# A change to a kernel

A Trainium2 kernel in raw Bass for eight cores. Each change is traced through the code before it is run; then its result is given, and at the end why.

## The inputs

From the reference program:

~~~python
D_MODEL = 1024
BATCH = 1
SEQ = 1024
DEPTH = 1
CHUNK = 64
CONV_DIM = 512
CONV_GROUPS = 8
CONV_WIDTH = 31
N_HEADS = 8
N_KV_HEADS = 2
HEAD_DIM = 64
GQA = N_HEADS // N_KV_HEADS
Q_DIM = N_HEADS * HEAD_DIM
KV_DIM = N_KV_HEADS * HEAD_DIM
MIX_DIM = CONV_DIM + Q_DIM
IN_DIM = 2 * CONV_DIM + Q_DIM + 2 * KV_DIM
WINDOW = 128
WINDOW_CHUNKS = WINDOW // CHUNK
BAND = WINDOW_CHUNKS * CHUNK
D_FF = 2816
N_SUB = 3
RES_WEIGHTS = (0.5, 1.0, 0.5)
EPS = 1e-6
NEG_INF = -1e30
kernel_name = "hymba_conformer_swa_sink_alibi_macaron"
_drawn_inputs = setup_inputs
def setup_inputs(seed: int = 0) -> dict:
    key = jax.random.key(seed)
    ks = jax.random.split(key, 20)
    f32 = jnp.float32
    def nrm(k, shape, fan_in):
        return jax.random.normal(k, shape, f32) * (fan_in ** -0.5)
    return {
        "x": jax.random.normal(ks[0], (BATCH, SEQ, D_MODEL), f32),
        "c": jax.random.normal(ks[1], (BATCH, D_MODEL), f32),
        "ada_w": nrm(ks[2], (DEPTH, D_MODEL, 3 * N_SUB * D_MODEL), D_MODEL),
        "ada_b": 0.01 * jax.random.normal(ks[3], (DEPTH, 3 * N_SUB * D_MODEL), f32),
        "norm_pre": 1.0 + 0.01 * jax.random.normal(ks[4], (DEPTH, N_SUB, D_MODEL), f32),
        "norm_post": 1.0 + 0.01 * jax.random.normal(ks[5], (DEPTH, N_SUB, D_MODEL), f32),
        "ffn1_w_gate": nrm(ks[6], (DEPTH, D_MODEL, D_FF), D_MODEL),
        "ffn1_w_up": nrm(ks[7], (DEPTH, D_MODEL, D_FF), D_MODEL),
        "ffn1_w_down": nrm(ks[8], (DEPTH, D_FF, D_MODEL), D_FF),
        "ffn2_w_gate": nrm(ks[9], (DEPTH, D_MODEL, D_FF), D_MODEL),
        "ffn2_w_up": nrm(ks[10], (DEPTH, D_MODEL, D_FF), D_MODEL),
        "ffn2_w_down": nrm(ks[11], (DEPTH, D_FF, D_MODEL), D_FF),
        "mix_w_in": nrm(ks[12], (DEPTH, D_MODEL, IN_DIM), D_MODEL),
        "conv_w": nrm(ks[13], (DEPTH, CONV_WIDTH, 1, CONV_DIM), CONV_WIDTH),
        "conv_b": 0.01 * jax.random.normal(ks[14], (DEPTH, CONV_DIM), f32),
        "conv_ln_g": 1.0 + 0.01 * jax.random.normal(ks[15], (DEPTH, CONV_DIM), f32),
        "conv_ln_b": 0.01 * jax.random.normal(ks[16], (DEPTH, CONV_DIM), f32),
        "attn_sinks": jax.random.normal(ks[17], (DEPTH, N_HEADS), f32),
        "mix_w_out": nrm(ks[18], (DEPTH, MIX_DIM, D_MODEL), MIX_DIM),
    }
def setup_inputs(seed=0):
    import zlib
    import numpy as np
    out = dict(_drawn_inputs(seed))
    spreads = {}
    factors = {'ada_b': 4.024,
     'norm_pre': 7.872,
     'norm_post': 8.0,
     'conv_b': 64.0,
     'conv_ln_g': 64.0,
     'conv_ln_b': 64.0,
     'attn_sinks': 8.0}
    for name, (base, spread) in spreads.items():
        noise = np.random.default_rng([zlib.crc32(name.encode()), seed]).standard_normal(out[name].shape)
        drawn = base * np.exp(spread * noise) if base else spread * noise
        out[name] = __import__('jax').numpy.asarray(drawn.astype(out[name].dtype))
    for name, factor in factors.items():
        out[name] = (out[name] * factor).astype(out[name].dtype)
    return out
~~~

## The kernel

This version passes the check below. Parts that the changes do not touch are left out, as marked.

~~~python
import numpy as np
import concourse.bass as bass
import concourse.mybir as mybir
from contextlib import ExitStack
from concourse.bass_utils import run_bass_kernel_spmd
F32, F32R = mybir.dt.float32, mybir.dt.float32r
ALU, ACT, AX = mybir.AluOpType, mybir.ActivationFunctionType, mybir.AxisListType
N_CORES = 8
P = 128
SEQ, D = 1024, 1024
KT = D // P
OWN = SEQ // N_CORES
CH = 64
HALO = CH
# ... lines 15 to 17 left out
CONV, TAPS = 512, 31
CT = CONV // P
NH, HD = 8, 64
EPS = 1e-6
RES = (0.5, 1.0, 0.5)
NEG = -1e30
NM = 9
BLK = 2048
RAW = 8
WS = 5
TOK = (HALO + OWN, HALO + OWN, OWN)
ADAB, NPRE, NPOST = 0, NM * KT, NM * KT + 3 * KT
# ... lines 30 to 34 left out
NCOLS = CCOL + KT
TILES = [(t, j) for j in range(CT) for t in "ba"] + [("k", 0), ("v", 0)] + [("q", g) for g in range(4)]
NT = len(TILES)
# ... lines 38 to 44 stand in the diff
def spread(blocks, steps):
    return [[b for n, b in enumerate(blocks) if n * steps // len(blocks) == i] for i in range(steps)]
def unit_steps(f):
    todo = unit_blocks(0, f)
# ... lines 49 to 54 left out
def unit_blocks(w, f):
    if w:
        return [("g2", f + 1, half) for half in range(2) if f + 1 < NU] + [("dn", 1, f)]
    todo = []
    if f + 3 < NF + 2:
        todo += [("gu", f + 3) if f + 3 < NF else ("in", f + 3 - NF)]
    return todo if f else [("gu", 2)] + todo
# ... lines 62 to 64 left out
ADA2 = ada_blocks(6, 7)
ADA0 = ada_blocks(0, 1)
ADA1 = [[]] * ADA1_AT + spread(ada_blocks(2, 3, 4), NF - 3 - ADA1_AT) + [ADA2[:1], ADA2[1:2], []]
GATE1, GATE_2 = ada_blocks(5), ada_blocks(8)
MIX_SPLIT = [("in", n) for n in range(4, NT // 2)] + [("out", 0)]
# ... lines 70 to 88 stand in the diff
def build_program():
    nc = bass.Bass("TRN2", target_bir_lowering=False)
    def ext(name, shape, kind="ExternalInput"):
# ... lines 92 to 98 stand in the diff
    y_d = ext("y", [OWN, D], "ExternalOutput")
    ctx = ExitStack()
    def sb(name, shape, dt=F32):
        return ctx.enter_context(nc.sbuf_tensor(name, shape, dt))
    def sem(name):
        return ctx.enter_context(nc.semaphore(name))
    with ctx:
# ... lines 106 to 110 left out
        work = sb("work", [P, 3 * D])
        xn = work[:, 0:D]
        ybuf, sbuf_s = work[:, D:2 * D], work[:, 2 * D:3 * D]
        tapd = work[:, :].rearrange("p (n k) -> p n k", n=DIAGS)
# ... lines 115 to 121 stand in the diff
        th, sg, a_f = sb("th", [P, 2 * P]), sb("sg", [P, 2 * P]), sb("a_f", [P, 2 * P])
        hf_buf = sb("hf_buf", [P, 2 * 2 * TOK[0]])
        hf = hf_buf[:, :].rearrange("p (n t) -> p n t", n=2)
        tB = sb("tB", [P, 2, TOK[0]])
# ... lines 126 to 134 left out
        ident, ones, fold = sb("ident", [P, P]), sb("ones", [P, P]), sb("fold", [P, HALO])
        cols = sb("cols_sb", [P, NCOLS])
        modacc, modcol = sb("modacc", [P, NM, KT]), sb("modcol", [P, NM, KT])
# ... lines 138 to 146 left out
        pgu = ctx.enter_context(nc.psum_tensor("pgu", [P, 4 * 512], F32))
        py = ctx.enter_context(nc.psum_tensor("py", [P, D], F32))
        ph = ctx.enter_context(nc.psum_tensor("ph", [P, D], F32))
# ... lines 150 to 153 left out
        T = TOK[0]
# ... lines 155 to 161 left out
        tap_col = cols[:, TAPC:TAPC + TAPS * CT].rearrange("p (t c) -> p t c", c=CT)
        convb_col = cols[:, CONVB:CONVB + CT]
        sink_col, valid = cols[:, SINK:SINK + NH], cols[:, VALID:VALID + 1]
# ... lines 165 to 177 stand in the diff
        t_mm, h_hi_r, h_lo_r = sem("t_mm"), sem("h_hi_r"), sem("h_lo_r")
        gate_mm, up_mm, g2_mm, down_mm = sem("gate_mm"), sem("up_mm"), sem("g2_mm"), sem("down_mm")
        halo_mm, py_mm = sem("halo_mm"), sem("py_mm")
        half_r, mean0_r = sem("half_r"), sem("mean0_r")
        gB_r, uB_r, th_r = sem("gB_r"), sem("uB_r"), sem("th_r")
        g_sum, sg_r, u_sum, a_r = sem("g_sum"), sem("sg_r"), sem("u_sum"), sem("a_r")
        th2_r, sg2_r, a2_r, a2_mm, act2_hi_r, act2_lo_r = (
            sem("th2_r"), sem("sg2_r"), sem("a2_r"), sem("a2_mm"), sem("act2_hi_r"), sem("act2_lo_r"))
        gdiag_r, gb_mm, gb_r = sem("gdiag_r"), sem("gb_mm"), sem("gb_r")
        yh_r, fold_mm = sem("yh_r"), sem("fold_mm")
# ... lines 188 to 194 stand in the diff
        pT_mm, pTa_r, pTv_r, o_mm = sem("pT_mm"), sem("pTa_r"), sem("pTv_r"), sem("o_mm")
        o_hi_r, o_lo_r = sem("o_hi_r"), sem("o_lo_r")
        mean_mm, cen_r, sq_r, var_mm = sem("mean_mm"), sem("cen_r"), sem("sq_r"), sem("var_mm")
        lroot_r, yn_r, lth_r, lf_r, c_hi_r, c_lo_r = sem("lroot_r"), sem("yn_r"), sem("lth_r"), sem("lf_r"), sem("c_hi_r"), sem("c_lo_r")
        out_mm, laf_r = sem("out_mm"), sem("laf_r")
        act_self, dve_self, pool_self = sem("act_self"), sem("dve_self"), sem("pool_self")
        class Chain:
            def __init__(self, eng, s):
                self.eng, self.s, self.n = eng, s, 0
            def __call__(self, ins):
                self.n += 1
                ins.then_inc(self.s, 1)
                self.eng.wait_ge(self.s, self.n)
            def mark(self, ins):
                self.n += 1
                ins.then_inc(self.s, 1)
# ... lines 211 to 217 left out
        def raw_at(b):
            n = AT[b]
            return raw[:, n % RAW, :], raw_in[n % RAW], 16 * (n // RAW + 1)
# ... lines 221 to 232 left out
        def split_at(b):
            return WN[b] + 1 + min(WN[b] + 1, len(HALVED))
# ... lines 235 to 241 stand in the diff
        @block.sync
# ... lines 243 to 256 stand in the diff
                            sp.wait_ge(ada_used, 2 * (DVE_ADAS.index(old) + 1))
                    elif old[:2] == ("dn", 0):
                        sp.wait_ge(*used(old))
# ... lines 260 to 267 stand in the diff
                    sp.dma_start(x_own[:, :], x_own_d).then_inc(x_in, 16)
                    sp.dma_start(x_halo[0:HALO, :], x_halo_d).then_inc(xh_in, 16)
            for n in range(2):
                d = slice(n * D // 2, (n + 1) * D // 2)
                sp.wait_ge(x1_r, 3 + n)
                sp.dma_start(y_d[:, d], x_own[:, d]).then_inc(y_out, 16)
            sp.wait_ge(y_out, 32)
        @block.gpsimd
        def _(pool):
            one = Chain(pool, pool_self)
            pool.memset(ones[:, :], 1.0)
# ... lines 279 to 284 stand in the diff
            pool.wait_ge(const_r, 1)
            for n in range(4):
                for hh in range(2):
                    one(pool.memset(slopes[CH * hh:CH * (hh + 1), n:n + 1], -(2.0 ** (-8.0 * (2 * n + hh + 1) / NH))))
# ... lines 289 to 292 left out
            def tap_diags(first, end):
                for n in range(first, end):
# ... lines 295 to 299 left out
                    if n >= DIAGS:
                        pool.wait_ge(tap_mm, n - DIAGS + 1)
                    nc.gpsimd.tensor_scalar(tapd[:, n % DIAGS, :], ident[:, :], tap_of(n), None, ALU.mult).then_inc(tapp_r, 1)
# ... lines 303 to 309 left out
        def _(a):
            one = Chain(a, act_self)
            act_fn = nc.scalar.activation
            def split_hi(b, first=0, end=BLK):
                src, landed, count = raw_at(b)
                a.wait_ge(landed, count)
                if WN[b] >= WS:
                    a.wait_ge(*used(WEIGHTS[WN[b] - WS]))
                act_fn(split_of(b)[0][:, first:end], src[:, first:end], ACT.Copy).then_inc(hi_r, 1)
            def sum_sq(n, src, col, rows, done):
                total = ssq[0:rows, n, col:col + 1]
                one(act_fn(sbuf_s[0:rows, :], src, ACT.Square, accum_out=total))
                act_fn(root[0:rows, n, col:col + 1], total, ACT.Sqrt, bias=eps_col[0:rows, :],
                       scale=1.0 / D).then_inc(done, 1)
            loads = iter(range(8))
# ... lines 325 to 330 stand in the diff
            def pre_norm(s, b=None):
                if s == 0:
                    a.wait_ge(const_r, 1)
                    a.wait_ge(x_in, 16)
                else:
                    a.wait_ge(x1_r, s)
# ... lines 337 to 343 left out
            def first_hats():
                a.wait_ge(rx_r, 1)
                act_fn(ybuf[:, :], x_own[:, :], ACT.Copy, scale=r_x[:, 0:1]).then_inc(xhat_r, 1)
                act_fn(sbuf_s[0:HALO, :], x_halo[0:HALO, :], ACT.Copy, scale=r_x[0:HALO, 1:2]).then_inc(xhath_r, 1)
            def h_hi(s, jj):
                if INPUT_BY[s][jj] == "V":
                    return
                n, T = 4 * s + jj, TOK[s]
                a.wait_ge(t_mm, n + 1)
                a.wait_ge(mods_r, mods_at(3 * s + 1, 2 * jj))
# ... lines 354 to 362 left out
            def ffn1():
                for f in range(NF):
# ... lines 365 to 375 left out
                    act_fn(th[:, 0:T], gs[:, :], ACT.Tanh, scale=0.5).then_inc(th_r, 1)
# ... lines 377 to 381 left out
                    act_fn(uB[:, :], up[:, T:2 * T], ACT.Copy).then_inc(uB_r, 1)
# ... lines 383 to 385 left out
            def act2_hi(f):
# ... lines 387 to 389 left out
                act_fn(act2(f)[:, 0:2 * P], bank(2 + f % 2)[:, 0:2 * P], ACT.Copy).then_inc(act2_hi_r, 1)
            def ffn2():
                for f in range(NU):
                    for n, b in enumerate(unit_blocks(1, f)):
                        if b != EARLY:
# ... lines 395 to 400 stand in the diff
                    act_fn(th[:, :], bank(f % 2)[:, 0:2 * P], ACT.Tanh, scale=0.5).then_inc(th2_r, 1)
                    if f == GATE2:
# ... lines 403 to 405 left out
            def gate(s):
                a.wait_ge(gb_mm, s + 1)
                if s:
                    a.wait_ge(x1_r, s)
                act_fn(gate_b[:, :], (pgu[:, 0:2 * 512], py[:, :], ph[:, :])[s], ACT.Copy).then_inc(gb_r, 1)
            def post_norm(s):
                for n in range(2):
                    d = slice(n * 512, (n + 1) * 512)
                    a.wait_ge(py_mm, 2 * s + n + 1)
                    act_fn(sbuf_s[:, d], py[:, d], ACT.Square, accum_out=half_ssq[:, s, n:n + 1]).then_inc(half_r, 1)
# ... lines 416 to 443 left out
            def tile(ti):
                kind, j = TILES[ti]
                a.wait_ge(proj_mm, ti + 1)
                if ti >= 2:
                    a.wait_ge(tile_r, ti - 1)
# ... lines 449 to 451 left out
                if kind == "b":
                    a.wait_ge(tile_r, ti + 1)
                    if j:
                        a.wait_ge(u_r, j)
                    act_fn(th[:, 0:T], gs[:, :], ACT.Tanh, scale=0.5).then_inc(pth_r, 1)
            def tap_diags(first, end):
                for n in range(first, end):
                    if POOL_DIAG[n]:
                        continue
                    if n >= DIAGS:
                        a.wait_ge(tap_mm, n - DIAGS + 1)
                    if n == 0:
                        a.wait_ge(lnh_r, 1)
                    act_fn(tapd[:, n % DIAGS, :], ident[:, :], ACT.Copy,
                           scale=tap_of(n)).then_inc(tapd_r, 1)
# ... lines 467 to 472 stand in the diff
                done = min(done + 3, DIAGS)
            tile(GLU)
# ... lines 475 to 477 left out
            a.wait_ge(tap_mm, PE_TAPS)
            for n, ct in enumerate(CONV_PE):
# ... lines 480 to 485 stand in the diff
            tile(GLU + 2)
            a.wait_ge(var_mm, 1)
            act_fn(ln_root[:, :], ph[:, 640:768], ACT.Sqrt, bias=eps_col[:, :], scale=1.0 / CONV).then_inc(lroot_r, 1)
# ... lines 489 to 499 left out
            act_fn(v_tok[:, :, :], ph[:, 256:512].rearrange("p (c d) -> p c d", c=2), ACT.Copy).then_inc(vt_r, 1)
            a.wait_ge(lf_r, 1)
            act_fn(mix_c[:, :, 0:OWN], ybuf[:, 512:1024].rearrange("p (c t) -> p c t", c=CT),
                   ACT.Copy).then_inc(c_hi_r, 1)
# ... lines 504 to 526 left out
        def _(dve):
            one = Chain(dve, dve_self)
            TTo, TS, STT = nc.vector.tensor_tensor, nc.vector.tensor_scalar, nc.vector.scalar_tensor_tensor
            def split_lo(b):
                dve.wait_ge(hi_r, split_at(b))
                hi, lo = split_of(b)
                TTo(lo, raw_at(b)[0], hi.bitcast(F32), ALU.subtract).then_inc(lo_r, 1)
            def split_lo_half(b, half):
                at = slice(half * D, (half + 1) * D)
                dve.wait_ge(hi_r, split_at(b) - 1 + half)
                hi, lo = split_of(b)
                TTo(lo[:, at], raw_at(b)[0][:, at], hi[:, at].bitcast(F32), ALU.subtract).then_inc(lo_r, 1)
            def ada(b, r):
                src, landed, count = raw_at(b)
                m, j = b[1] // 4, 2 * (b[1] % 4) + r
                if r == 0:
                    dve.wait_ge(landed, count)
                half = src[:, r * D:(r + 1) * D]
                STT(half, half, 1.0, silu_c[:, :], ALU.mult, ALU.mult,
# ... lines 546 to 566 stand in the diff
                    ins = STT(amul[:, s, at], modcol[:, m, at], 1.0, of(NPRE + KT * s),
                              ALU.add, ALU.mult)
                if part == 2:
                    one(ins)
                    ins = STT(gcol[:, s, at], modcol[:, m, at], RES[s], of(NPOST + KT * s), ALU.mult, ALU.mult)
# ... lines 572 to 589 stand in the diff
                    self.y, self.v, self.t = dst[:, at], var[:, n, at], newt[:, n, at]
                    if halves is None:
                        TS(self.v, ssq[:, n, at], 1.0 / D, EPS, ALU.mult, ALU.add)
# ... lines 593 to 595 left out
                def middle(self):
                    dve.wait_ge(dve_self, self.at)
                    self.at = one.mark(STT(self.t, self.y, self.v, self.y, ALU.mult, ALU.mult))
                def end(self):
                    dve.wait_ge(dve_self, self.at)
                    self.at = one.mark(STT(self.y, self.t, 3.0, self.y, ALU.subtract, ALU.mult))
                def ready(self):
                    dve.wait_ge(dve_self, self.at)
# ... lines 604 to 620 left out
            def h_full(s, jj):
                n, T = 4 * s + jj, TOK[s]
# ... lines 623 to 633 left out
            def h_lo(s, jj):
                n, T = 4 * s + jj, TOK[s]
# ... lines 636 to 647 left out
            def ffn1():
                late = []
                for f in range(NF):
# ... lines 651 to 663 left out
                    STT(sg[:, 0:T], th[:, 0:T], 1.0, gs[:, :], ALU.add, ALU.mult).then_inc(sg_r, 1)
                    dve.wait_ge(uB_r, f + 1)
                    TTo(us[:, :], up[:, 0:T], uB[:, :], ALU.add).then_inc(u_sum, 1)
# ... lines 667 to 670 left out
                    STT(act1(f), us[:, :], 0.5, sg[:, 0:T], ALU.mult, ALU.mult).then_inc(a_r, 1)
                    for b, r in halves[-1:]:
                        ada(b, r)
            def act2_lo(f):
                dve.wait_ge(act2_hi_r, f + 1)
                at = act2(f)
                TTo(at[:, 2 * P:4 * P], bank(2 + f % 2)[:, 0:2 * P], at[:, 0:2 * P].bitcast(F32),
                    ALU.subtract).then_inc(act2_lo_r, 1)
            def ffn2():
                for f in range(NU):
                    for n, b in enumerate(unit_blocks(1, f)):
                        split_lo(b)
# ... lines 683 to 689 stand in the diff
                    dve.wait_ge(th2_r, f + 1)
                    STT(sg[:, :], th[:, :], 1.0, gate_up[:, 0:2 * P], ALU.add, ALU.mult).then_inc(sg2_r, 1)
# ... lines 692 to 694 left out
                    STT(a_f[:, :], sg[:, :], 0.5, gate_up[:, 2 * P:4 * P], ALU.mult, ALU.mult).then_inc(a2_r, 1)
                act2_lo(NU - 1)
            def residual(s):
                dve.wait_ge(gb_r, s + 1)
                for n in range(2):
                    d = slice(n * 512, (n + 1) * 512)
                    dve.wait_ge(half_r, 2 * s + n + 1)
                    if n == 0:
                        TS(mean0[:, s:s + 1], half_ssq[:, s, 0:1], 1.0 / D, EPS, ALU.mult, ALU.add).then_inc(mean0_r, 1)
                    at = one.mark(TTo(xn[:, d], py[:, d], gate_b[:, d], ALU.mult))
# ... lines 705 to 707 left out
                dve.wait_ge(dve_self, at)
                parts = 2 if s == 2 else 1
                for n in range(parts):
                    d = slice(n * D // parts, (n + 1) * D // parts)
                    STT(x_own[:, d], xn[:, d], r_y[:, 0:1], x_own[:, d], ALU.mult, ALU.add).then_inc(x1_r, 1)
            def second_input():
                dve.wait_ge(ssqh_r, 2)
                halo = InverseNorm(r_y, 1, 1)
                dve.wait_ge(x1_r, 1)
                TTo(xn[0:HALO, :], pgu[0:HALO, 2 * 512:4 * 512], gate_b[0:HALO, :], ALU.mult)
                halo.all()
                STT(x_halo[0:HALO, :], xn[0:HALO, :], r_y[0:HALO, 1:2], x_halo[0:HALO, :], ALU.mult,
                    ALU.add).then_inc(x1h_r, 1)
# ... lines 721 to 725 left out
                InverseNorm(r_x, 2, 1).all()
                for n in range(2):
# ... lines 728 to 734 stand in the diff
            def halo_copy():
                dve.wait_ge(halo_mm, 1)
                dve.wait_ge(gb_mm, 1)
                for n in range(2):
                    d = slice(n * 512, (n + 1) * 512)
                    nc.vector.tensor_copy(ybuf[:, d], ph[:, d]).then_inc(yh_r, 1)
            def constants():
# ... lines 742 to 747 left out
                dve.wait_ge(const_r, 1)
                TTo(fold[:, :], ident[:, 0:HALO], ident[:, HALO:P], ALU.add)
                TS(maskadd[:, :], valid, 1.0, NEG, ALU.subtract, ALU.mult)
                one(STT(dist[:, 1, :], dist[:, 1, :], -1.0, dist[:, 1, :], ALU.mult, ALU.max))
                TS(dist[:, 0, 0:HALO], dist[:, 1, 0:HALO], valid, maskadd[:, 0:1], ALU.mult, ALU.add)
                nc.vector.tensor_copy(dist[:, 0, HALO:P], dist[:, 1, HALO:P]).then_inc(dist_r, 1)
            dve.wait_ge(thcol_r, 1)
            STT(silu_col[:, :], tanh_col[:, :], 1.0, cols[:, CCOL:CCOL + KT], ALU.add, ALU.mult).then_inc(silucol_r, 1)
            constants()
            dve.wait_ge(thc_r, 1)
            STT(silu_c[:, :], ybuf[:, :], 1.0, pgu[:, 0:D], ALU.add, ALU.mult).then_inc(silu_r, 1)
            dve.wait_ge(silu_r, 1)
            adas(ADA0[4:5])
# ... lines 761 to 774 left out
            adas(ADA1[NF - 2])
            halo_copy()
            residual(0)
# ... lines 778 to 784 stand in the diff
            def conv_tap(ct, tap):
                src = u_buf[:, ct, HALO - TAPS + 1 + tap:HALO - TAPS + 1 + tap + OWN]
# ... lines 787 to 790 left out
                if tap < 2:
                    if tap == 1 and ct != CONV_DVE[0]:
                        dve.wait_ge(conv_v, CONV_DVE.index(ct))
                    ins = TS(to, src, wt, convb_col[:, ct:ct + 1] if tap == 0 else 0.0, ALU.mult, ALU.add)
                else:
                    dve.wait_ge(dve_self, chain[tap % 2])
                    ins = STT(to, src, wt, to, ALU.mult, ALU.add)
                chain[tap % 2] = one.mark(ins)
                if tap == TAPS - 1:
                    dve.wait_ge(dve_self, one.n)
                    TTo(cacc[:, ct, :], cacc[:, ct, :], codd[:, :], ALU.add).then_inc(conv_v, 1)
            def tile(ti):
                kind, j = TILES[ti]
                b = bank(ti % 4)
                dve.wait_ge(tB_r, ti + 1)
                lo = tB[:, ti % 2, :]
                if kind == "b":
                    TTo(gs[:, :], b[:, 0:T], lo, ALU.add).then_inc(tile_r, 1)
                elif kind == "a":
                    TTo(us[:, :], b[:, 0:T], lo, ALU.add).then_inc(tile_r, 1)
                    dve.wait_ge(tile_r, ti + 1)
# ... lines 812 to 814 left out
                elif kind in "kv":
                    TTo((k_buf if kind == "k" else v_buf)[:, :], b[:, 0:T], lo, ALU.add).then_inc(tile_r, 1)
                else:
                    own = slice(HALO, T)
                    STT(q_buf[:, :, j, :], b[:, own].rearrange("p (c t) -> p c t", c=2), float(HD) ** -0.5,
                        lo[:, own].rearrange("p (c t) -> p c t", c=2), ALU.mult, ALU.add).then_inc(tile_r, 1)
            taps = [(ct, tap) for ct in CONV_DVE for tap in range(TAPS)]
            done = 0
            for ti in range(GLU):
                tile(ti)
                if ti >= 2:
# ... lines 826 to 843 stand in the diff
            last.then_inc(cen_r, 1)
# ... lines 845 to 853 stand in the diff
            one(TTo(ln_var[:, :], ln_var[:, :], ln_r[:, :], ALU.mult))
            one(TTo(ln_var[:, :], ln_var[:, :], ln_r[:, :], ALU.mult))
            one(STT(ln_r[:, :], ln_var[:, :], 3.0, ln_r[:, :], ALU.subtract, ALU.mult))
# ... lines 857 to 863 left out
            nc.vector.tensor_copy(gate_b[:, :], py[:, :]).then_inc(gb_r, 1)
# ... lines 865 to 867 left out
            STT(ybuf[:, 512:1024], ybuf[:, 512:1024], 1.0, ybuf[:, 0:512], ALU.add, ALU.mult).then_inc(lf_r, 1)
# ... lines 869 to 902 left out
            for c in range(2):
                last = TTo(mix_a[:, :, OWN + CH * c:OWN + CH * (c + 1)],
# ... lines 905 to 916 stand in the diff
        def _(pe):
            mm = nc.tensor.matmul
            def transposes(s):
                T = TOK[s]
# ... lines 921 to 936 left out
            def row_part(m, blocks, tiles=range(KT)):
                for i in blocks:
                    src, landed, count = raw_at(("ada", ADA * m + i))
                    pe.wait_ge(landed, count)
                    for k in tiles:
                        last = mm(ph[0:1, i * PAIR:(i + 1) * PAIR], silu_col[:, k:k + 1], src[:, k * PAIR:(k + 1) * PAIR],
# ... lines 943 to 948 stand in the diff
                    last = mm(ph[:, j:j + 1], mod_row[:, j * P:(j + 1) * P], ones[0:1, 0:1], start=True, stop=True)
                last.then_inc(col_mm, 1)
            def project(dst, s, whi, wlo, tiles=range(KT), own=False):
                hv = h_view(s)
                for k in tiles:
                    w = slice(k * P, (k + 1) * P)
                    at, h_k, h_hi = dst[:, 0:2 * T], hv[:, k, :], hv[:, k, 0:T]
                    to = dst[:, 0:T]
                    if own:
                        at, h_k = (x.rearrange("p (c t) -> p c t", c=2)[:, :, HALO:T] for x in (at, h_k))
# ... lines 959 to 1002 left out
            def dn_half(f):
                src, landed, count = raw_at(("dn", 0, f // 2))
# ... lines 1005 to 1025 left out
            def down2(f):
                b = ("dn", 1, f)
                wait_split(pe, b)
                pe.wait_ge(act2_lo_r, f + 1)
                at = act2(f)
# ... lines 1031 to 1047 stand in the diff
                    gate_up(f)
                    if f >= 2:
                        if f % 2:
# ... lines 1051 to 1068 left out
            def ffn2():
                hv = h_view(2)
                for f in range(NU):
                    if f >= 2:
                        pe.wait_ge(a2_r, f - 1)
                    for half in range(2):
# ... lines 1075 to 1079 left out
                        for jj in range(2 * half, 2 * half + 2):
                            tiles = [(k, k - half * KT // 2) for k in (2 * jj, 2 * jj + 1)]
                            if f == 0:
                                pe.wait_ge(*((h_lo_r, 8 + jj + 1) if jj else (h_hi_r, "".join(INPUT_BY)[:9].count("S"))))
# ... lines 1084 to 1087 left out
                                pe.wait_ge(h_lo_r, 8 + 1)
                            for k, i in tiles:
                                last = mm(bank(f % 2), hv[:, k, OWN:2 * OWN], hi[:, i, :], start=False, stop=k == KT - 1)
# ... lines 1091 to 1096 stand in the diff
                down2(NU - 1)
            pe.wait_ge(const_r, 1)
            pe.wait_ge(c_in, 16)
            for n in range(2):
                last = mm(bank(n), ones[0:1, :], c_row[:, n * 512:(n + 1) * 512], start=True, stop=True)
            last.then_inc(c_mm, 1)
            pe.wait_ge(silucol_r, 1)
            row_part(0, range(ADA))
# ... lines 1105 to 1114 stand in the diff
                    wait_split(pe, b)
                if ti >= 4:
                    pe.wait_ge(tile_r, ti - 3)
                hi, lo = (x[:, (ti % 2) * D:(ti % 2 + 1) * D] for x in split_of(b))
                project(bank(ti % 4), 1, hi, lo, own=TILES[ti][0] == "q").then_inc(proj_mm, 1)
            def first_tiles():
                b = ("in", 0)
                wait_split(pe, b)
                for jj in range(4):
                    pe.wait_ge(h_lo_r, 4 + jj + 1)
                    for ti in range(2):
                        hi, lo = (x[:, ti * D:(ti + 1) * D] for x in split_of(b))
                        last = project(bank(ti), 1, hi, lo, range(2 * jj, 2 * jj + 2))
                        if jj == 3:
                            last.then_inc(proj_mm, 1)
# ... lines 1130 to 1136 stand in the diff
                    mm(ph[:, P * i:P * (i + 1)], tapd[:, n % DIAGS, :],
                       u_buf[:, ct, HALO - TAPS + 1 + tap:HALO - TAPS + 1 + tap + OWN],
                       start=tap == 0, stop=tap == TAPS - 1).then_inc(tap_mm, 1)
            def out_rows(kt):
# ... lines 1141 to 1153 left out
                for d in banks:
                    last = mm(py[:, d], mix[:, OWN:2 * OWN], hi[:, d], start=False, stop=False)
                last.then_inc(out_mm, 1)
# ... lines 1157 to 1172 stand in the diff
                last = mm(ph[:, 640:768], ones[:, :], ybuf[:, P * ct:P * (ct + 1)], start=ct == 0, stop=ct == CT - 1)
# ... lines 1174 to 1179 stand in the diff
                last = nc.tensor.transpose(ph[:, 256 + c * P:256 + (c + 1) * P], v_buf[:, c * CH:c * CH + P], ident[:, :])
            last.then_inc(vt_mm, 1)
            pe.wait_ge(tile_r, NT)
# ... lines 1183 to 1190 left out
                last.then_inc(s_mm, 1)
            pe.wait_ge(gb_r, 2)
# ... lines 1193 to 1199 stand in the diff
                    last = nc.tensor.transpose(bank(2 + kv)[:, i * P:(i + 1) * P], s_view[:, 4 * kv + i, :], ident[:, :])
                last.then_inc(pT_mm, 1)
            for kv in range(2):
                pe.wait_ge(pTv_r if kv else pTa_r, 1)
                for c in range(2):
                    at = (4 * kv + 2 * c) * P
# ... lines 1206 to 1215 stand in the diff
_PROGRAM = {}
def kernel(x, c, ada_w, ada_b, norm_pre, norm_post, ffn1_w_gate, ffn1_w_up, ffn1_w_down,
           ffn2_w_gate, ffn2_w_up, ffn2_w_down, mix_w_in, conv_w, conv_b, conv_ln_g, conv_ln_b,
           attn_sinks, mix_w_out):
    def arr(v):
        return np.asarray(v, dtype=np.float32)
    def columns(v):
        return arr(v).reshape(-1, P).T
    shared = {"c_row": np.ascontiguousarray(arr(c).reshape(1, D))}
    def feature_tiles(w):
        w = arr(w)
        return w.reshape(KT, P, -1, P).transpose(2, 1, 0, 3).reshape(-1, P, D)
    def pairs(t):
        return np.ascontiguousarray(t.reshape(-1, 2, P, D).transpose(0, 2, 1, 3)).reshape(-1, P, BLK)
# ... lines 1230 to 1241 stand in the diff
    for i, d in enumerate((ffn1_w_down, ffn2_w_down)):
        shared[f"dn{i}"] = pairs(arr(d)[0])
# ... lines 1244 to 1247 left out
    for kind, j in TILES:
        at = starts[kind](j)
# ... lines 1250 to 1252 left out
    for kt in range(KT):
        at = [kt * P] if kt < CT else [CONV + (kt - 4) * HD, CONV + kt * HD]
# ... lines 1255 to 1273 left out
~~~

## The check

Each version is built for the chip and then run in the instruction-level simulator with its race detector on. The run must end, and the outputs must be finite and agree with the reference within bounds. A version can fail by a data race, a semaphore race, a deadlock, NaN or inf, wrong values, a read of memory that it has not written, or a refusal by the build. The simulator fills memory that was never written with NaN and refuses most reads of bytes that still belong to an earlier tile.

## Change 1, to the kernel above

~~~diff
--- before.py
+++ after.py
@@ -38,7 +38,7 @@
 GLU = 2 * CT
 DIAGS = 24
 ADA = KT // 2
-ROW_BLOCKS = {0: ADA, 5: 3, 8: 3}
+ROW_MODS = {0: (0, 1, 2, 3), 5: (0, 1, 2, 3), 6: (2, 3), 7: (0, 1, 2, 3), 8: (0, 1, 2, 3)}
 PAIR = 2 * P
 def ada_blocks(*mods):
     return [("ada", ADA * m + n) for m in mods for n in range(ADA)]
@@ -70,19 +70,19 @@
 CONV_DVE, CONV_PE = (0, 1), (2, 3)
 PE_TAPS = TAPS * len(CONV_PE)
 POOL_DIAG = [n % 5 in (1, 3) if n < DIAGS else n % 4 == 1 for n in range(PE_TAPS)]
-MIX = [("in", 2), *GATE1[:2], ("in", 3), *GATE1[2:], ("row", 1), ("in", 4), ADA2[2], ("in", 5), ADA2[3],
-       ("in", 6), ("out", 0), ("out", 1), ADA2[4], ("out", 2), ADA2[5], ("out", 3), ("g2", 0, 0), ADA2[6], ADA2[7],
-       *GATE_2[:ROW_BLOCKS[8]], ("g2", 0, 1), ("row", 2)]
+GROUPS = [GATE1, ADA2[2:6], ADA2[6:8], GATE_2]
+MIX = [("in", 2), *GROUPS[0], *GROUPS[1][:2], ("in", 3), *GROUPS[1][2:], ("in", 4), ("in", 5), ("in", 6), ("out", 0), *GROUPS[2],
+       ("out", 1), ("out", 2), ("out", 3), ("g2", 0, 0), ("g2", 0, 1), *GROUPS[3]]
 STREAM = [ADA0[n] for n in (0, 1, 4, 2, 3, 5, 6)] + [("gu", 0), ADA0[7], ("gu", 1)]
 for unit in range(NF):
     STREAM += unit_down(unit) + unit_blocks(0, unit) + ADA1[unit]
 STREAM += MIX
 for unit in range(NU):
-    STREAM += unit_blocks(1, unit) + (GATE_2[ROW_BLOCKS[8]:] if unit == 0 else [])
+    STREAM += unit_blocks(1, unit)
 AT = {b: n for n, b in enumerate(STREAM)}
-WEIGHTS = [b for b in STREAM if b[0] not in ("ada", "row") and b[:2] != ("dn", 0)]
+WEIGHTS = [b for b in STREAM if b[0] != "ada" and b[:2] != ("dn", 0)]
 WN = {b: n for n, b in enumerate(WEIGHTS)}
-PE_ADAS = [b for b in STREAM if b[0] == "ada" and b[1] % ADA < ROW_BLOCKS.get(b[1] // ADA, 0)]
+PE_ADAS = [b for b in STREAM if b[0] == "ada" and b[1] % ADA in ROW_MODS.get(b[1] // ADA, ())]
 DVE_ADAS = [b for b in STREAM if b[0] == "ada" and b not in PE_ADAS]
 HALVED = (("gu", 0), ("gu", 1))
 EARLY = ("g2", 1, 0)
@@ -92,7 +92,7 @@
         return nc.dram_tensor(name, shape, F32, kind=kind).ap()
     x_own_d, x_halo_d = ext("x_own", [OWN, D]), ext("x_halo", [HALO, D])
     c_d, cols_d = ext("c_row", [1, D]), ext("cols", [P, NCOLS])
-    ada_d, rows_d = ext("ada", [4 * NM, P, BLK]), ext("gate_rows", [2, 1, BLK])
+    ada_d = ext("ada", [4 * NM, P, BLK])
     gu_d, g2_d = ext("gu", [NF, P, BLK]), ext("g2", [NU, 2, P, BLK])
     dn_d = [ext(f"dn{i}", [NF // 2, P, BLK]) for i in range(2)]
     in_d, out_d = ext("w_in", [NT // 2, P, BLK]), ext("w_out", [KT // 2, P, BLK])
@@ -115,7 +115,9 @@
         gate_b = sb("gate_b", [P, D])
         pT = xn
         silu_c = sb("silu_c", [P, D])
-        silu_col, tanh_col = sb("silu_col", [P, KT]), sb("tanh_col", [P, KT])
+        silu_pad, tanh_col = sb("silu_pad", [P, KT, 32]), sb("tanh_col", [P, KT])
+        silu_col = silu_pad[:, :, 0]
+        mod_rows = silu_c[:, :]
         c_row = x_halo[0:1, :]
         gB, uB = sb("gB", [P, TOK[0]]), sb("uB", [P, TOK[0]])
         gs, us = sb("gs", [P, TOK[0]]), sb("us", [P, TOK[0]])
@@ -165,13 +167,15 @@
         s_view = sbuf_s[:, :].rearrange("p (i k) -> p i k", i=NH)
         gate_buf = (ybuf, gate_b, x_halo)
         mod_row = xn[0:1, :]
+        mod_bank = (ph, py, py, ph)
+        mod_cols = (ph[:, 768:768 + KT], py[:, 512:512 + KT], py[:, 512:512 + KT], ph[:, 768:768 + KT])
         raw_in = [sem(f"raw_in{i}") for i in range(RAW)]
         c_in, cols_in, x_in, xh_in = sem("c_in"), sem("cols_in"), sem("x_in"), sem("xh_in")
         y_out = sem("y_out")
         const_r, dist_r, iota_r, lnh_r = sem("const_r"), sem("dist_r"), sem("iota_r"), sem("lnh_r")
         c_mm, thc_r, silu_r = sem("c_mm"), sem("thc_r"), sem("silu_r")
         thcol_r, silucol_r = sem("thcol_r"), sem("silucol_r")
-        row_mm, row_r, col_mm = sem("row_mm"), sem("row_r"), sem("col_mm")
+        row_mm, row_r, col_mm, grp_r = sem("row_mm"), sem("row_r"), sem("col_mm"), sem("grp_r")
         ada_used, mods_r = sem("ada_used"), sem("mods_r")
         hi_r, lo_r = sem("hi_r"), sem("lo_r")
         ssq_r, ssqh_r, rx_r, xhat_r, xhath_r = sem("ssq_r"), sem("ssqh_r"), sem("rx_r"), sem("xhat_r"), sem("xhath_r")
@@ -188,7 +192,7 @@
         x1_r, x1h_r = sem("x1_r"), sem("x1h_r")
         proj_mm, tB_r, tile_r = sem("proj_mm"), sem("tB_r"), sem("tile_r")
         pth_r, u_r = sem("pth_r"), sem("u_r")
-        tapd_r, tapp_r, tap_mm, grow_r = sem("tapd_r"), sem("tapp_r"), sem("tap_mm"), sem("grow_r")
+        tapd_r, tapp_r, tap_mm = sem("tapd_r"), sem("tapp_r"), sem("tap_mm")
         conv_v, conv_a = sem("conv_v"), sem("conv_a")
         vt_mm, vt_r = sem("vt_mm"), sem("vt_r")
         s_mm, s_r, mx_r, p_r, pn_r = sem("s_mm"), sem("s_r"), sem("mx_r"), sem("p_r"), sem("pn_r")
@@ -235,7 +239,7 @@
         def split_of(b):
             return w_hi[:, WN[b] % WS, :], w_lo[:, WN[b] % WS, :]
         def mods_at(m, j=KT - 1):
-            return m + 1 + (m > 1 or m == 1 and j >= KT // 2)
+            return {0: 1, 1: 2 + (j >= KT // 2), 2: 4, 3: 5, 4: 6, 5: 8, 6: 9, 7: 11, 8: 12}[m]
         def wait_split(eng, b):
             eng.wait_ge(lo_r, split_at(b))
         block = ctx.enter_context(nc.Block())
@@ -243,14 +247,12 @@
         def _(sp):
             sp.dma_start(c_row[:, :], c_d).then_inc(c_in, 16)
             sp.dma_start(cols[:, :], cols_d).then_inc(cols_in, 16)
-            sources = {"ada": lambda b: ada_d[b[1]], "row": lambda b: rows_d[b[1] - 1], "gu": lambda b: gu_d[b[1]], "g2": lambda b: g2_d[b[1], b[2]],
+            sources = {"ada": lambda b: ada_d[b[1]], "gu": lambda b: gu_d[b[1]], "g2": lambda b: g2_d[b[1], b[2]],
                        "dn": lambda b: dn_d[b[1]][b[2]], "in": lambda b: in_d[b[1]], "out": lambda b: out_d[b[1]]}
             for n, b in enumerate(STREAM):
                 if n >= RAW:
                     old = STREAM[n - RAW]
-                    if old[0] == "row":
-                        sp.wait_ge(grow_r, old[1])
-                    elif old[0] == "ada":
+                    if old[0] == "ada":
                         if old in PE_ADAS:
                             sp.wait_ge(row_mm, PE_ADAS.index(old) + 1)
                         else:
@@ -260,8 +262,6 @@
                     else:
                         wait_split(sp, old)
                 dst, landed, _ = raw_at(b)
-                if b[0] == "row":
-                    dst = dst[0:1, :]
                 sp.dma_start(dst, sources[b[0]](b)).then_inc(landed, 16)
                 if n == 3:
                     sp.wait_ge(c_mm, 1)
@@ -279,6 +279,7 @@
             pool.memset(ssq[:, :, :], 1.0)
             pool.memset(root[:, :, :], 1.0)
             pool.memset(eps_col[:, :], EPS)
+            pool.memset(silu_pad[:, :, :], 0.0)
             one(pool.memset(ident[:, :], 0.0))
             pool.affine_select(out=ident[:, :], in_=ident[:, :], compare_op=ALU.not_equal, fill=1.0,
                                base=0, pattern=[[-1, P]], channel_multiplier=1).then_inc(const_r, 1)
@@ -325,6 +326,14 @@
             def modulation_row():
                 a.wait_ge(row_mm, ADA)
                 act_fn(mod_row, ph[0:1, :], ACT.Copy).then_inc(row_r, 1)
+            def group_rows(g):
+                a.wait_ge(row_mm, PE_ADAS.index(GROUPS[g][-1]) + 1)
+                if g:
+                    a.wait_ge(col_mm, g + 1)
+                else:
+                    a.wait_ge(ada_used, 2 * len(DVE_ADAS))
+                width = PAIR * len(GROUPS[g])
+                act_fn(mod_rows[:, 0:width], mod_bank[g][:, 0:width], ACT.Copy).then_inc(grp_r, 1)
             def load_table(fn):
                 n = next(loads)
                 act_fn(loaded[:, n:n + 1], eps_col[:, :], fn)
@@ -395,6 +404,8 @@
                             split_hi(b)
                         if f and n == 0:
                             act2_hi(f - 1)
+                    if f == 0:
+                        group_rows(3)
                     a.wait_ge(g2_mm, 2 * f + 2)
                     if f:
                         a.wait_ge(sg2_r, f)
@@ -467,6 +478,8 @@
             done = 0
             for ti in range(GLU):
                 tile(ti)
+                if ti in (2, 6):
+                    group_rows(ti // 4)
                 if ti % 2:
                     split_hi(MIX_SPLIT[ti // 2])
                 tap_diags(done, min(done + 3, DIAGS))
@@ -480,6 +493,7 @@
                 last = act_fn(cacc[:, ct, :], ph[:, P * n:P * (n + 1)], ACT.Identity, bias=convb_col[:, ct:ct + 1])
             last.then_inc(conv_a, 1)
             split_hi(("out", 1))
+            group_rows(2)
             split_hi(("out", 2))
             a.wait_ge(cen_r, 1)
             act_fn(ybuf[:, 0:512], cacc[:, :, :].rearrange("p c t -> p (c t)"), ACT.Square).then_inc(sq_r, 1)
@@ -546,21 +560,27 @@
                     accum_out=modacc[:, m, j:j + 1]).then_inc(ada_used, 1)
                 if m == 1 and j % 4 == 3:
                     modulation(m, j - 3, j + 1)
-                elif m not in (1, 7) and j == KT - 1:
-                    modulation(m, 2 * ROW_BLOCKS.get(m, 0), KT)
+                elif m > 1 and j == 2 * (ADA - len(ROW_MODS.get(m, ()))) - 1:
+                    modulation(m, 0, j + 1)
             def adas(blocks):
                 for b in blocks:
                     for r in range(2):
                         ada(b, r)
-            def modulation(m, first, end):
+            def modulation(m, first, end, group=None):
                 s, part, at = m // 3, m % 3, slice(first, end)
-                if m == 0:
+                sums = modacc[:, m, at]
+                if group is not None:
+                    dve.wait_ge(col_mm, group + 2)
+                    c = 2 * GROUPS[group].index(("ada", ADA * m + first // 2))
+                    sums = mod_cols[group][:, c:c + end - first]
+                elif m == 0:
                     dve.wait_ge(col_mm, 1)
+                    sums = ph[:, at]
                 else:
                     dve.wait_ge(ada_used, 2 * (DVE_ADAS.index(("ada", ADA * m + (end - 1) // 2)) + 1))
                 def of(n):
                     return cols[:, n + first:n + end]
-                ins = STT(modcol[:, m, at], ph[:, at] if m == 0 else modacc[:, m, at], 0.5, of(ADAB + KT * m),
+                ins = STT(modcol[:, m, at], sums, 0.5, of(ADAB + KT * m),
                           ALU.mult, ALU.add)
                 if part == 1:
                     one(ins)
@@ -572,18 +592,9 @@
                 ins.then_inc(mods_r, 1)
             def gate_diag(s):
                 dve.wait_ge(mods_r, mods_at(3 * s + 2))
-                for j in range(2 * ROW_BLOCKS[3 * s + 2] if s else 0, KT):
+                for j in range(KT):
                     last = TS(gate_buf[s][:, j * P:(j + 1) * P], ident[:, :], gcol[:, s, j:j + 1], None, ALU.mult)
                 last.then_inc(gdiag_r, 1)
-            def gate_row(s):
-                src, landed, count = raw_at(("row", s))
-                m = 3 * s + 2
-                width = PAIR * ROW_BLOCKS[m]
-                row = gate_buf[s][0:1, 0:width]
-                dve.wait_ge(landed, count)
-                dve.wait_ge(row_mm, PE_ADAS.index(("ada", ADA * m + ROW_BLOCKS[m] - 1)) + 1)
-                one(STT(row, ph[0:1, 0:width], 0.5, src[0:1, 0:width], ALU.mult, ALU.add))
-                STT(row, row, -0.5 * RES[s], src[0:1, D:D + width], ALU.mult, ALU.mult).then_inc(grow_r, 1)
             class InverseNorm:
                 def __init__(self, dst, n, col, halves=None):
                     at = slice(col, col + 1)
@@ -683,7 +694,7 @@
                         if f and n == 0:
                             act2_lo(f - 1)
                     if f == 1:
-                        adas(GATE_2[ROW_BLOCKS[8]:])
+                        modulation(8, 0, KT, 3)
                     if f == GATE2 - 1:
                         gate_diag(2)
                     gate_up = bank(f % 2)
@@ -728,7 +739,6 @@
                     d = slice(n * D // 2, (n + 1) * D // 2)
                     TS(sbuf_s[0:HALO, d], x_halo[0:HALO, d], r_x[0:HALO, 1:2], None, ALU.mult).then_inc(xhath_r, 1)
             def third_input():
-                modulation(7, 0, KT)
                 dve.wait_ge(ssq_r, 5)
                 InverseNorm(r_x, 4, 0).all()
                 own_hat()
@@ -778,7 +788,6 @@
             second_input()
             h_input(1)
             split_lo(("in", 2))
-            adas(GATE1[ROW_BLOCKS[5]:])
             dve.wait_ge(lnh_r, 1)
             dve.wait_ge(dist_r, 1)
             chain = [0, 0]
@@ -826,18 +835,17 @@
                     for ct, tap in taps[done:done + 5]:
                         conv_tap(ct, tap)
                     done += 5
-                if ti in (0, 1, 4, 5):
-                    ada(ADA2[2 + ti // 4], ti % 2)
-                if ti == 1:
-                    gate_row(1)
+                if ti == 4:
+                    modulation(5, 0, KT, 0)
                 if ti % 2:
                     split_lo(("in", 3 + ti // 2))
+            modulation(6, KT // 2, KT, 1)
+            modulation(7, 0, KT // 2, 1)
             tile(GLU)
             tile(GLU + 1)
             for ct, tap in taps[done:]:
                 conv_tap(ct, tap)
             split_lo(("out", 0))
-            ada(ADA2[4], 0)
             dve.wait_ge(mean_mm, 1)
             for ct in range(CT):
                 last = STT(cacc[:, ct, :], ph[:, 512:640], -1.0 / CONV, cacc[:, ct, :], ALU.mult, ALU.add)
@@ -845,9 +853,8 @@
             gate_diag(1)
             split_lo(("out", 1))
             tile(GLU + 2)
-            ada(ADA2[4], 1)
             split_lo(("out", 2))
-            adas(ADA2[5:6])
+            modulation(7, KT // 2, KT, 2)
             dve.wait_ge(lroot_r, 1)
             TS(ln_var[:, :], ph[:, 640:768], 1.0 / CONV, EPS, ALU.mult, ALU.add)
             one(nc.vector.reciprocal(ln_r[:, :], ln_root[:, :]))
@@ -905,12 +912,10 @@
                            bank(0)[:, 256 * c:256 * (c + 1)].rearrange("p (g t) -> p g t", g=4),
                            mix_a[:, :, CH * c:CH * (c + 1)].bitcast(F32), ALU.subtract)
             last.then_inc(o_lo_r, 1)
-            adas(ADA2[6:8])
             split_lo(("g2", 0, 1))
             residual(1)
             third_input()
             h_input(2)
-            gate_row(2)
             ffn2()
             residual(2)
         @block.tensor
@@ -943,6 +948,20 @@
                                   start=k == 0, stop=k == KT - 1)
                     if k == KT - 1:
                         last.then_inc(row_mm, 1)
+            def group_mm(g, blocks):
+                for i in blocks:
+                    src, landed, count = raw_at(GROUPS[g][i])
+                    pe.wait_ge(landed, count)
+                    dst = mod_bank[g][:, i * PAIR:(i + 1) * PAIR]
+                    for k in range(KT):
+                        q = slice(32 * (k % 4), 32 * (k % 4) + 32)
+                        last = mm(dst[q, :], silu_pad[:, k, :], src[:, k * PAIR:(k + 1) * PAIR], start=k < 4, stop=k >= 4)
+                    last.then_inc(row_mm, 1)
+            def group_down(g):
+                pe.wait_ge(grp_r, g + 1)
+                for j in range(2 * len(GROUPS[g])):
+                    last = mm(mod_cols[g][:, j:j + 1], mod_rows[:, j * P:(j + 1) * P], ones[:, 0:1], start=True, stop=True)
+                last.then_inc(col_mm, 1)
             def row_down():
                 pe.wait_ge(row_r, 1)
                 for j in range(KT):
@@ -1031,17 +1050,10 @@
                 rows_out([(at[:, r * P:(r + 1) * P], at[:, (2 + r) * P:(3 + r) * P], *halves(b)[r]) for r in range(2)],
                          f == 0, f == NU - 1, down_mm)
             def gate(s):
-                if s:
-                    pe.wait_ge(grow_r, s)
                 pe.wait_ge(gdiag_r, s + 1)
-                row = PAIR * ROW_BLOCKS[3 * s + 2] if s else 0
                 for first in range(0, D, PAIR):
                     d = slice(first, first + PAIR)
-                    dst = (pgu, py, ph)[s][:, d]
-                    if first < row:
-                        last = mm(dst, ones[0:1, :], gate_buf[s][0:1, d], start=True, stop=True)
-                    else:
-                        last = mm(dst, ones[:, :], gate_buf[s][:, d], start=True, stop=True)
+                    last = mm((pgu, py, ph)[s][:, d], ones[:, :], gate_buf[s][:, d], start=True, stop=True)
                 last.then_inc(gb_mm, 1)
             def ffn1():
                 for f in range(NF):
@@ -1091,6 +1103,8 @@
                         last.then_inc(g2_mm, 1)
                     if f:
                         down2(f - 1)
+                    else:
+                        group_down(3)
                     if f == GATE2:
                         gate(2)
                 act_rows(NU - 1)
@@ -1105,10 +1119,10 @@
             row_down()
             transposes(0)
             ffn1()
-            row_part(5, range(0, 2))
-            row_part(5, [2], range(KT // 2))
+            group_mm(0, range(4))
+            pe.wait_ge(x1_r, 1)
+            group_mm(1, range(0, 2))
             transposes(1)
-            row_part(5, [2], range(KT // 2, KT))
             def tile(ti):
                 b = ("in", ti // 2)
                 if ti % 2 == 0:
@@ -1130,7 +1144,6 @@
             def conv(i):
                 ct = CONV_PE[i]
                 pe.wait_ge(u_r, ct + 1)
-                pe.wait_ge(grow_r, 1)
                 for tap in range(TAPS):
                     n = TAPS * i + tap
                     pe.wait_ge(*diag_by(n))
@@ -1157,16 +1170,25 @@
             first_tiles()
             for ti in range(2, GLU):
                 tile(ti)
+                if ti == 2:
+                    group_mm(1, range(2, 4))
+                if ti == 3:
+                    group_down(0)
+                if ti == 7:
+                    group_down(1)
             tile(GLU)
             tile(GLU + 1)
             for i in range(len(CONV_PE)):
                 conv(i)
+            pe.wait_ge(mods_r, mods_at(6) + 1)
+            group_mm(2, range(2))
             pe.wait_ge(conv_v, len(CONV_DVE))
             pe.wait_ge(conv_a, 1)
             for ct in range(CT):
                 last = mm(ph[:, 512:640], ones[:, :], cacc[:, ct, :], start=ct == 0, stop=ct == CT - 1)
             last.then_inc(mean_mm, 1)
             tile(GLU + 2)
+            group_down(2)
             tile(GLU + 3)
             pe.wait_ge(sq_r, 1)
             for ct in range(CT):
@@ -1174,6 +1196,7 @@
             last.then_inc(var_mm, 1)
             tile(GLU + 4)
             tile(GLU + 5)
+            pe.wait_ge(mods_r, mods_at(7))
             gate(1)
             pe.wait_ge(tile_r, GLU + 2)
             for c in range(2):
@@ -1193,7 +1216,6 @@
             for kt in range(CT):
                 out_rows(kt)
             pe.wait_ge(vt_r, 1)
-            row_part(8, [0], range(KT // 2))
             for kv in range(2):
                 pe.wait_ge(pn_r, kv + 1)
                 for i in range(4):
@@ -1206,10 +1228,9 @@
                     last = mm(bank(0)[kv * HD:(kv + 1) * HD, 256 * c:256 * (c + 1)],
                               v_tok[:, c, kv * HD:(kv + 1) * HD], pT[:, at:at + 2 * P], start=True, stop=True)
             last.then_inc(o_mm, 1)
-            row_part(8, [0], range(KT // 2, KT))
             for kt in range(CT, KT):
                 out_rows(kt)
-            row_part(8, range(1, ROW_BLOCKS[8]))
+            group_mm(3, range(4))
             transposes(2)
             ffn2()
     return nc
@@ -1230,12 +1251,10 @@
     ada = arr(ada_w)[0].reshape(D, NM, D).transpose(1, 0, 2)
     blocks = []
     for m, w in enumerate(ada):
-        by_pe = ROW_BLOCKS.get(m, 0)
         natural = w.reshape(KT, P, ADA, PAIR).transpose(2, 1, 0, 3).reshape(ADA, P, BLK)
-        blocks += [natural[:by_pe], pairs(w.T.reshape(KT, P, D))[by_pe:]]
-    shared["ada"] = np.concatenate(blocks)
-    shared["gate_rows"] = np.stack([np.concatenate([arr(ada_b)[0].reshape(NM, D)[3 * s + 2], arr(norm_post)[0, s]])
-                                    for s in (1, 2)]).reshape(2, 1, BLK)
+        turned = pairs(w.T.reshape(KT, P, D))
+        blocks += [(natural if n in ROW_MODS.get(m, ()) else turned)[n] for n in range(ADA)]
+    shared["ada"] = np.stack(blocks)
     shared["gu"] = np.concatenate([feature_tiles(arr(w)[0]) for w in (ffn1_w_gate, ffn1_w_up)], axis=2)
     both = np.stack([arr(w)[0].reshape(2, KT // 2, P, NU, 2 * P) for w in (ffn2_w_gate, ffn2_w_up)], axis=4)
     shared["g2"] = np.ascontiguousarray(both.transpose(3, 0, 2, 1, 4, 5)).reshape(NU, 2, P, BLK)
~~~

### Trace

1. Hunks in order.
- Tables: `ROW_BLOCKS` becomes `ROW_MODS`; `GROUPS` and a new `MIX`; the "row" blocks go; `PE_ADAS`/`DVE_ADAS` change.
- DRAM: `gate_rows` goes.
- SBUF: `silu_pad` [P,8,32] with `silu_col = silu_pad[:, :, 0]`; `mod_rows` aliases `silu_c`.
- PSUM: `mod_bank`, `mod_cols` in ph and py.
- Semaphores: `grp_r` added, `grow_r` gone, `mods_at` a table.
- SP: row branches go.
- Pool: `memset(silu_pad, 0)` before `const_r`.
- ACT: `group_rows` at ti 2, ti 6, after out1, and in ffn2 f=0.
- DVE: `modulation` gains a group form; `gate_row` and several adas go.
- PE: `group_mm`, `group_down`, a simpler `gate`, no `grow_r` waits.
- Host: block layout chosen per block.

2. Counts. PE_ADAS in stream order: mod 0 (4), G0 (4), G1 (4), G2 (2), G3 (4). PE issues them in that order with one `row_mm` each, so `group_rows` waits 8, 12, 14, 18. DVE_ADAS: mods 1 to 4 (16) plus mod 6 blocks 0 and 1, so 18 blocks and 36 `ada_used`. All are issued by `adas(ADA1[NF - 2])`, before ACT overwrites `silu_c`; `ada_used >= 36` closes the alias.

3. `mods_r`: mod 1's first half gives 1, mod 0 gives 2, mod 1's second half gives 3, mods 2, 3, 4 give 4, 5, 6. Mod 6's first half fires at `j == 2*(4-2)-1 = 3`, giving 7. Then mod 5 gives 8, mod 6 upper 9, mod 7 lower 10, mod 7 upper 11, mod 8 12. The table reads 5:8, 6:9, 7:11, 8:12. Agreement.

4. Column indices. Mod 6 first=4: block 26 is index 0 of G1, columns 0:4. Mod 7 first=0: block 28 is index 2, columns 4:8. Mod 7 first=4: block 30 is index 0 of G2. Mods 5 and 8 start at 0. `natural` holds 256 output features per block, so column j is feature tile j, and the host uses the same `ROW_MODS` test.

5. `group_mm` arithmetic. k=0..3 start in quadrants 0, 32, 64, 96; k=4..7 accumulate there. The Trainium skill (PSUM) says a `first_mm` clears written-bits for the bank in the quadrants written only, so k=1 does not disturb k=0. Block i=1 shares bank 0 with finished block 0: bits clear, data stays. The output is 32 partitions per quadrant, so all 128 rows of each copied column are written. Column 0 of the stationary operand is silu and the others should be zero, so `ones[:, 0:1]` sums four live rows. Start partitions 0/32/64/96 are legal column tiles.

6. Group 0 in ph. `group_mm(0)` follows ffn1, at the place where the old row_part wrote both ph banks. ACT copies after `row_mm >= 8`; PE `group_down(0)` waits `grp_r >= 1`, then writes ph 768:776 in bank 1. DVE reads it at ti=4 after `col_mm >= 2`. Does removing `grow_r` from conv expose ph bank 0? PE has already passed the `grp_r` wait, so the ACT read is over. The mean write in bank 1 waits `conv_v`, which DVE raises after its read.

7. Groups 1 and 2 in py. `pe.wait_ge(x1_r, 1)` puts group 1 after residual(0). `group_mm(2)` waits `mods_r >= 10`, after the DVE read of py 512:520. `gate(1)` waits 11, after the group 2 read. The destinations of `transposes` are left out, so whether they touch py cannot be read here.

8. Group 3 in ph: it starts after `vt_r` and `gb_r >= 2`. ACT copies at ffn2 f=0, PE goes down after the f=0 halves, DVE reads at f=1, and `gate(2)` waits `gdiag_r >= 3`, which follows that read on DVE.

9. Deadlock over raw slots? MIX positions: in2 0, G0 1-4, G1 5,6, in3 7, G1 8,9, in4 10, in5 11, in6 12, out0 13, G2 14,15, out1 16. PE needs positions 5 and 6 before `transposes(1)`; they replace stream elements 3 and 2 before MIX, which belong to ffn1's last units (`in` 1, an ada, a down block). `unit_blocks` places `in` 1 in unit NF-2, and adas are consumed before residual(0). Position 15 replaces in3, split at ti=1. Position 16 replaces G1[2], used after tile 2. No cycle appears.

10. Cross-engine waits. PE's `group_down(1)` after tile 7 needs ACT past tile 6, which needs `proj_mm` 7 and `tile_r` 5: available. ACT's `group_rows(2)` precedes its `cen_r` wait, and PE's `group_mm(2)` precedes the mean. PE's `mods_r >= 10` needs DVE past the GLU loop, whose `col_mm >= 3` comes before conv. This progresses.

11. New memory: who orders the two writers of `silu_pad`? Pool writes every byte: `pool.memset(silu_pad[:, :, :], 0.0)`, published by the later `const_r`. DVE writes column 0: `dve.wait_ge(thcol_r, 1)`, then `STT(silu_col[:, :], tanh_col..., cols...)`. DVE's `const_r` wait is inside `constants()`, called after that STT. Before the change `silu_col` had no Pool writer, so no such order was needed.

12. Could `thcol_r` carry `const_r` through ACT? Its increment is on left-out lines. The STT's visible inputs are the `cols` DMA and `tanh_col`, neither made by Pool. SP issues `cols` without waiting on Pool. The printed `const_r` wait on ACT is in `pre_norm(0)`. ACT could wait earlier, for example before a `load_table`, which reads `eps_col`; that is not visible. `c_mm` does follow `const_r` on PE, but it feeds `thc_r`, which DVE waits on only after `constants()`.

13. Consequence: on printed lines memset and STT overlap in `silu_pad[:, :, 0]` with no edge. If the memset lands last, silu becomes zero for PE; a happens-before detector reports the pair whichever lands first. PE's own read is ordered after both (`const_r`, `silucol_r`).

14. Remaining: `gate_diag` over all 8 tiles waits `mods_at`; `gate` reads full diagonals. `silu_pad` adds 992 bytes per partition; the SBUF total cannot be formed from the printed lines.

15. Weighing: counts, groups and banks close. The one unclosed access is the Pool clear of `silu_pad` against the DVE write of `silu_col`, right at the start. The forecast is a data race there, tempered by the hidden ACT line that raises `thcol_r`, which could supply the order.

Verdict before the run: it fails with a data race (chance of passing: 45 in 100).

### Result

The version failed with a data race.

~~~text
RaceCondition: Single-core race (core 0)
WRITE(silu_pad) without proper synchronization with prior op WRITE(silu_pad) which is Pool instruction #9, but this WRITE is only synchronized with Pool instructions through #4.
Prior Instruction I-280 :  PL Memset out=[dt.float32@silu_pad_set:[[256, 128], [1, 256]]] mode=Const constant=0 
Current Instruction I-1099 : DVE TensorScalarPtr out=[dt.float32@silu_pad_set:[[256, 128], [32, 8]]] in=[dt.float32@tanh_col_set:[[8, 128], [1, 8]], 1, dt.float32@cols_sb_set+265:[[273, 128], [1, 8]]] op0=AluOpType.add reverse0=False op1=AluOpType.mult reverse1=False apply_transpose=False is_tensor_scalar_addr=False is_scalar_tensor_tensor=True is_tensor_tensor_scan=False negate_second_output=False  update:S[silucol_r]++1
~~~

## Trying a fix

Step 11 found this: Pool #9 is `pool.memset(silu_pad[:, :, :], 0.0)`, and I-1099 is the DVE STT into `silu_col`, ordered only through Pool #4. It needs the memset's completion first. `const_r`, which already publishes that memset, can supply it directly at the STT.

~~~diff
--- before.py
+++ after.py
@@ -762,4 +762,5 @@
                 TS(dist[:, 0, 0:HALO], dist[:, 1, 0:HALO], valid, maskadd[:, 0:1], ALU.mult, ALU.add)
                 nc.vector.tensor_copy(dist[:, 0, HALO:P], dist[:, 1, HALO:P]).then_inc(dist_r, 1)
+            dve.wait_ge(const_r, 1)
             dve.wait_ge(thcol_r, 1)
             STT(silu_col[:, :], tanh_col[:, :], 1.0, cols[:, CCOL:CCOL + KT], ALU.add, ALU.mult).then_inc(silucol_r, 1)
~~~

The DVE write now follows the Pool instruction that raises `const_r`, and so the clear before it. Pool reaches that increment without waiting on DVE in the printed lines, so no cycle appears, and no count changes. The remaining risk is a fault the race hid: the left-out destinations of `transposes(1)` could meet group 1's sums in `py`. The retained group layout otherwise closes, which makes a pass more likely than not. Chance of passing: 77 in 100.

The patched version passed the check.

The pass confirms that the patch cures the fault: DVE now takes `const_r` before it writes `silu_col`. The try's doubt about `transposes(1)` did not come true in the simulator; the patched version was not run on a chip. No part of the change is given up. The later `const_r` wait in `constants()` becomes redundant.

## Why change 1 failed

The rule comes from the message: a write must be synchronized with another engine's prior write to the same bytes. Before the change `silu_col` was its own tensor with no Pool writer printed.

A chip could be harmed. The Trainium skill's architecture page says engines run in parallel and synchronize only through semaphores. A clear landing last would zero column 0, and PE would form modulation from zeros (not run).

The trace in hindsight. The trace's forecast was right. Steps 11 and 13 decided it and hold. Step 12 left open whether `thcol_r` carries Pool's order through left-out ACT lines. The message shows that DVE had some Pool order at the STT, but too little to cover the clear. Step 10 is incomplete: tile 6 is a `b` tile, so ACT also waits there for `tile_r` 7 and `u_r` 3, and the patched version's run meets both waits. The recount agrees: `row_mm` 8, 12, 14, 18; 18 DVE blocks and 36 `ada_used`; `mods_r` 9, 11, 12 for modulations 6, 7, 8; 992 added bytes. Step 7 (the destinations of `transposes`), step 9 (`unit_down`), step 12 (what raises `thc_r` and `thcol_r`) and step 14 (the space total) rested partly on left-out lines. The patched version's pass leaves no simulator failure in them.

To carry over. When a change turns a tensor into a view of a larger buffer that another engine clears, check that every other writer of that view is ordered after the clear, directly or through the signals of other engines.
